# A change to a kernel

A Trainium2 kernel in Tile. Each change is traced through the code before it is run; then its result is given, and at the end why.

## The inputs

From the reference program:

~~~python
D_MODEL = 1024
BATCH = 1
SEQ = 1024
DEPTH = 1
SB_HEADS = 8
SB_HEAD_DIM = 64
SB_WIDTH = SB_HEADS * SB_HEAD_DIM
Q_BLOCK = 128
DN_HEADS = 4
DN_HEAD_DIM = 128
DN_WIDTH = DN_HEADS * DN_HEAD_DIM
CONV_K = 4
CHUNK = 64
N_EXPERTS = 16
N_GROUPS = 4
EXPERTS_PER_GROUP = N_EXPERTS // N_GROUPS
TOP_K = 2
D_EXPERT = 512
ROUTE_BLOCK = 128
DEEPNORM_ALPHA = (2 * DEPTH) ** 0.25
DEEPNORM_BETA = (8 * DEPTH) ** -0.25
LN_EPS = 1e-5
NORM_EPS = 1e-6
PROJ_SPLITS = (SB_WIDTH, SB_WIDTH, SB_WIDTH, DN_WIDTH, DN_WIDTH, DN_WIDTH, DN_WIDTH, DN_HEADS, DN_HEADS, D_MODEL, D_MODEL)
VALUE_COLS = (2, 5)
PROJ_WIDTH = sum(PROJ_SPLITS)
kernel_name = "stickbreak_gdn_gated_hybrid_moe"
_drawn_inputs = setup_inputs
def setup_inputs(seed: int = 0) -> dict:
    key = jax.random.key(seed)
    ks = jax.random.split(key, 20)
    f32 = jnp.float32
    L, D, E, F = DEPTH, D_MODEL, N_EXPERTS, D_EXPERT
    nrm = lambda k, shape: jax.random.normal(k, shape, f32)
    x = nrm(ks[0], (BATCH, SEQ, D))
    col_scale = jnp.concatenate([jnp.full((wd,), DEEPNORM_BETA if i in VALUE_COLS else 1.0, f32) for i, wd in enumerate(PROJ_SPLITS)])
    w_in = nrm(ks[1], (L, D, PROJ_WIDTH)) * (D ** -0.5) * col_scale
    conv_w = nrm(ks[2], (L, CONV_K, 3 * DN_WIDTH)) * (CONV_K ** -0.5)
    a_log = jnp.log(jax.random.uniform(ks[3], (L, DN_HEADS), f32, 1.0, 16.0))
    dt = jnp.exp(jax.random.uniform(ks[4], (L, DN_HEADS), f32, math.log(1e-3), math.log(1e-1)))
    dt_bias = dt + jnp.log(-jnp.expm1(-dt))
    onorm_g = 1.0 + 0.02 * nrm(ks[5], (L, DN_HEAD_DIM))
    w_br_a = nrm(ks[6], (L, SB_WIDTH, D)) * (SB_WIDTH ** -0.5) * DEEPNORM_BETA
    w_br_b = nrm(ks[7], (L, DN_WIDTH, D)) * (DN_WIDTH ** -0.5) * DEEPNORM_BETA
    w_o = nrm(ks[8], (L, D, D)) * (D ** -0.5) * DEEPNORM_BETA
    ln1_g = 1.0 + 0.02 * nrm(ks[9], (L, D))
    ln1_b = 0.01 * nrm(ks[10], (L, D))
    w_router = nrm(ks[11], (D, E)) * (D ** -0.5)
    router_bias = 0.01 * nrm(ks[12], (E,))
    w_gate = nrm(ks[13], (L, E, D, F)) * (D ** -0.5) * DEEPNORM_BETA
    w_up = nrm(ks[14], (L, E, D, F)) * (D ** -0.5) * DEEPNORM_BETA
    w_down = nrm(ks[15], (L, E, F, D)) * (F ** -0.5) * DEEPNORM_BETA
    ln2_g = 1.0 + 0.02 * nrm(ks[16], (L, D))
    ln2_b = 0.01 * nrm(ks[17], (L, D))
    return {"x": x, "w_in": w_in, "conv_w": conv_w, "a_log": a_log, "dt_bias": dt_bias, "onorm_g": onorm_g, "w_br_a": w_br_a, "w_br_b": w_br_b, "w_o": w_o, "ln1_g": ln1_g, "ln1_b": ln1_b, "w_router": w_router, "router_bias": router_bias, "w_gate": w_gate, "w_up": w_up, "w_down": w_down, "ln2_g": ln2_g, "ln2_b": ln2_b}
def setup_inputs(seed=0):
    import zlib
    import numpy as np
    out = dict(_drawn_inputs(seed))
    spreads = {}
    factors = {'onorm_g': 28.582, 'ln1_b': 4.713, 'router_bias': 3.047, 'ln2_g': 8.167, 'ln2_b': 16.442}
    for name, (base, spread) in spreads.items():
        noise = np.random.default_rng([zlib.crc32(name.encode()), seed]).standard_normal(out[name].shape)
        drawn = base * np.exp(spread * noise) if base else spread * noise
        out[name] = __import__('jax').numpy.asarray(drawn.astype(out[name].dtype))
    for name, factor in factors.items():
        out[name] = (out[name] * factor).astype(out[name].dtype)
    return out
~~~

## The kernel

This version passes the check below. Parts that the changes do not touch are left out, as marked.

~~~python
import math
from contextlib import ExitStack
import concourse.bass as bass
import concourse.tile as tile
from concourse import mybir
import concourse._compat as _compat
def _warn_once_fixed(msg, *args, **kwargs):
    kwargs.pop("level", None)
_compat.warn_once_per_call_stack = _warn_once_fixed
_compat.log.warn_once_per_call_stack = _warn_once_fixed
try:
    bass.log.warn_once_per_call_stack = _warn_once_fixed
except Exception:
    pass
FT = mybir.dt.float32
FR = mybir.dt.float32r
BF = mybir.dt.bfloat16
I32 = mybir.dt.int32
AF = mybir.ActivationFunctionType
OP = mybir.AluOpType
AX = mybir.AxisListType
P = 128
D = 1024
S = 1024
NB = S // P
KT = D // P
HA = 8
DA = 64
HB = 4
NE = 16
FE = 512
ALPHA = 2.0 ** 0.25
LN_EPS = 1e-5
NORM_EPS = 1e-6
C_QA, C_KA, C_VA, C_QB, C_KB, C_VB, C_ZB, C_BA, C_GA, C_GB = (
    0, 512, 1024, 1536, 2048, 2560, 3072, 3584, 3592, 4616)
PW = 5640
JUNK = 128
def _free(ap):
    n = 1
    for _, c in ap.ap[1:]:
        n *= c
    return n
def _span(ap):
    pitch, parts = ap.ap[0]
    off = ap.offset if isinstance(ap.offset, int) else 0
    p0, f0 = divmod(off, pitch) if pitch else (0, off)
    lo = hi = f0
    for st, n in ap.ap[1:]:
        d = st * (n - 1)
        lo, hi = lo + min(d, 0), hi + max(d, 0)
    return ap.tensor.name, p0, p0 + parts, lo, hi
class Clock:
    def __init__(self):
        self.eng = {}
        self.acc = {}
    def ready(self, sp, writes_only, eng=None):
        t = 0.0
        for p0, p1, lo, hi, wr, end, e, lat in self.acc.get(sp[0], ()):
            if (wr or not writes_only) and p0 < sp[2] and sp[1] < p1 and lo <= sp[4] and sp[3] <= hi:
                t = max(t, end + (lat if e != eng else 50.0 if e == "V" else 0.0))
        return t
    def op(self, eng, cost, outs, ins, lat=100.0):
        t = self.eng.get(eng, 0.0)
        for a in ins:
            t = max(t, self.ready(a, True, eng))
        for a in outs:
            t = max(t, self.ready(a, False, eng))
        e = t + cost
        self.eng[eng] = e
        for lst, wr in ((ins, False), (outs, True)):
            for n, p0, p1, lo, hi in lst:
                old = self.acc.setdefault(n, [])
                new = (p0, p1, lo, hi, wr)
                old[:] = [o for o in old if o[:5] != new or o[6] != eng][-40:]
                old.append(new + (e, eng, lat))
class Engine:
    def __init__(self, clk, name, real):
        self.clk, self.name, self.real = clk, name, real
    def __getattr__(self, op):
        fn = getattr(self.real, op)
        def call(*args, **kw):
            aps = [a for a in args if isinstance(a, bass.AP)]
            outs = [kw[k] for k in ("out", "accum_out") if isinstance(kw.get(k), bass.AP)]
            ins = [a for k, a in kw.items() if isinstance(a, bass.AP) and k not in ("out", "accum_out")]
            if "out" in kw:
                ins += aps
            else:
                outs.append(aps[0])
                ins += aps[1:]
            o = outs[0] if "out" in kw else aps[0]
            n = max([_free(o)] + [_free(a) for a in ins])
            lat = 100.0
            eng = self.name
            if "dma" in op:
                cost = 128.0 * n * 4 / 330.0 + 150.0
                lat = 1900.0
                if eng == "G":
                    self.clk.eng["G"] = self.clk.eng.get("G", 0.0) + 1000.0
                eng = "D"
            elif eng == "T":
                dt = ins[-1].dtype
                if op == "transpose":
                    cost = 109.0
                elif dt == FR:
                    cost = 0.427 * max(_free(o), 252)
                elif dt == FT:
                    cost = 1.7 * max(_free(o), 126)
                else:
                    cost = 0.427 * max(_free(o), 64)
            elif eng == "V":
                fast = op in ("tensor_scalar", "tensor_copy", "memset")
                cost = 65.0 + n * (0.53 if fast else 1.05)
            elif eng == "A":
                cost = 60.0 + 0.87 * n + (93.0 if len(ins) > 1 or len(outs) > 1 else 0.0)
            else:
                cost = 100.0 + n * (165.0 if kw.get("op") == OP.pow else 2.4 if op == "tensor_tensor" else
                                    4.6 if op == "tensor_scalar" else 1.1)
            self.clk.op(eng, cost, [_span(a) for a in outs], [_span(a) for a in ins], lat)
            return fn(*args, **kw)
        return call
WIDTH = 2
NEW = 15
MANUAL = 0
def build(ctx, tc, x, w_in, conv_w, a_log, dt_bias, onorm_g, w_br_a, w_br_b, w_o, ln1_g, ln1_b,
          w_router, router_bias, w_gate, w_up, w_down, ln2_g, ln2_b, out, dbg=None, stop=None):
    nc = tc.nc
    if MANUAL == 1:
        ctx.enter_context(tc.manual_schedule())
    clk = Clock()
    V, A, G, T, Q = (Engine(clk, n, e) for n, e in (("V", nc.vector), ("A", nc.scalar), ("G", nc.gpsimd),
                                                    ("T", nc.tensor), ("Q", nc.sync)))
    dbg = dbg or {}
    kp = ctx.enter_context(tc.tile_pool(name="consts", bufs=1))
    dp = ctx.enter_context(tc.tile_pool(name="dram", bufs=1, space=bass.MemoryType.DRAM))
    first = ExitStack()
    sp = first.enter_context(tc.tile_pool(name="slots", bufs=43))
    hp = first.enter_context(tc.tile_pool(name="halves", bufs=6))
    tp = first.enter_context(tc.tile_pool(name="small", bufs=3))
    pool = {"ps": first.enter_context(tc.tile_pool(name="psum", bufs=8, space=bass.MemoryType.PSUM))}
    def s4(shape, dt=FT, name="s"):
        return sp.tile(shape, dt, name=name, tag="s4")
    def s2(shape, dt=FT, name="h"):
        return hp.tile(shape, dt, name=name, tag="s2")
    def ps(shape, dt=FT, name="p", tag="ps"):
        return pool[tag].tile(shape, dt, name=name, tag=tag)
    def view(ap, off, dims):
        return bass.AP(tensor=ap.tensor, offset=ap.offset + off, ap=dims)
    def copy(o, i, scale=1.0):
        A.activation(o, i, AF.Copy, scale=scale)
    def lo_part(lo, src, hi):
        V.tensor_tensor(lo, src, hi.bitcast(FT), op=OP.subtract)
    def rsqrt_(o, src, n, mul, eps, post=None):
        t = tp.tile([P, n], FT, name="rs", tag="rs")
        V.tensor_scalar(t, src, mul, eps, op0=OP.mult, op1=OP.add)
        G.tensor_tensor(o, t, mhalf[:, :n], op=OP.pow)
        if post is not None:
            V.tensor_scalar(o, o, post, None, op0=OP.mult)
    jp = kp.tile([P, P], I32, name="jp")
    G.iota(jp, pattern=[[1, P]], base=0, channel_multiplier=-1)
    ident = kp.tile([P, P], FT, name="ident")
    V.tensor_scalar(ident, jp, 0.0, None, op0=OP.is_equal)
    uinc = kp.tile([P, P], FT, name="uinc")
    V.tensor_scalar(uinc, jp, 0.0, None, op0=OP.is_ge)
    lstr = kp.tile([P, P], FT, name="lstr")
    V.tensor_scalar(lstr, jp, 0.0, None, op0=OP.is_lt)
    ustr_b = kp.tile([P, P], BF, name="ustr_b")
    V.tensor_scalar(ustr_b, jp, 0.0, None, op0=OP.is_gt)
    ones = kp.tile([P, P], FT, name="ones")
    V.memset(ones, 1.0)
    ones_b = kp.tile([P, P], BF, name="ones_b")
    V.memset(ones_b, 1.0)
    mhalf = kp.tile([P, 16], FT, name="mhalf")
    V.memset(mhalf, -0.5)
    pidx = kp.tile([P, 1], I32, name="pidx")
    G.iota(pidx, pattern=[[0, 1]], base=0, channel_multiplier=1)
    cidx = kp.tile([P, P], I32, name="cidx")
    G.iota(cidx, pattern=[[1, P]], base=0, channel_multiplier=0)
    lvl = []
    pbi = kp.tile([P, 4], I32, name="pbi")
    pb = kp.tile([P, 4], FT, name="pb")
    ei = s4([P, 4, P], I32, "ei")
    eq = s4([P, 4, P], FT, "eq")
    for i in range(4):
        V.tensor_scalar(pbi[:, i:i + 1], pidx, 4 + i, None, op0=OP.logical_shift_right)
        V.tensor_scalar(ei[:, i, :], cidx, 4 + i, None, op0=OP.logical_shift_right)
    V.tensor_copy(pb, pbi)
    V.tensor_copy(eq, ei)
    for i in range(4):
        V.tensor_scalar(eq[:, i, :], eq[:, i, :], pb[:, i:i + 1], None, op0=OP.is_equal)
    for i in range(3):
        m = kp.tile([P, P], FT, name=f"lvl{i}")
        V.tensor_tensor(m, eq[:, i + 1, :], eq[:, i, :], op=OP.subtract)
        V.tensor_tensor(m, m, uinc, op=OP.mult)
        lvl.append(m)
    bm = kp.tile([P, NB], FT, name="bm")
    V.tensor_copy(bm, eq[:, 0, :].rearrange("p (b s) -> p b s", s=16)[:, :, 0])
    xh = [s4([P, S], FR, f"xh{k}") for k in range(KT)]
    xl = [s4([P, S], FR, f"xl{k}") for k in range(KT)]
    xt = {}
    def x_load(half):
        for b in range(4 * half, 4 * half + 4):
            xt[b] = s4([P, D], FT, "xt")
            Q.dma_start(xt[b], x[0, b * P:(b + 1) * P, :])
    def x_part(half):
        for k in range(KT):
            pt = ps([P, 4, P], name="xT")
            for b in range(4):
                T.transpose(pt[:, b, :], xt[4 * half + b][:, k * P:(k + 1) * P], ident)
            sl = slice(half * 512, half * 512 + 512)
            f = pt.rearrange("p a b -> p (a b)")
            copy(xh[k][:, sl], f)
            lo_part(xl[k][:, sl], f, xh[k][:, sl])
    def split_slot(raw, shape, name):
        h = s4(shape, FR, name + "h")
        copy(h, raw)
        l = s4(shape, FR, name + "l")
        lo_part(l, raw, h)
        return h, l
    def R(*aps):
        return max(clk.ready(_span(a), True) for a in aps)
    def run_jobs(jobs, width, fillers=()):
        jobs = list(jobs)
        active = []
        fill = list(fillers)
        while jobs or active:
            while jobs and len(active) < width:
                active.append([jobs.pop(0), 0.0])
            now = clk.eng.get("T", 0.0)
            pick = next((j for j in active + fill if j[1] <= now), None)
            if pick is None:
                pick = min(active + fill, key=lambda j: j[1])
            try:
                pick[1] = next(pick[0])
            except StopIteration:
                (active if pick in active else fill).remove(pick)
        return fill
    class Weights:
        def __init__(self, order):
            self.order, self.raw, self.ready = list(order), [], []
        def load(self):
            if not self.order:
                return
            c0 = self.order.pop(0)
            raw = s4([P, 1024], FT, "wr")
            if isinstance(c0, int):
                Q.dma_start(raw.rearrange("p (k c) -> p k c", k=KT),
                            view(w_in, c0, [[PW, P], [P * PW, KT], [1, P]]))
            elif c0[0] == "v":
                Q.dma_start(raw.rearrange("p (k c) -> p k c", k=4),
                            view(w_in, C_VA + 256 * c0[1] + 4 * P * PW * c0[2],
                                 [[PW, P], [P * PW, 4], [1, 256]]))
            else:
                for i, wb in enumerate((w_br_a, w_br_b)):
                    Q.dma_start(raw[:, 512 * i:512 * i + 512].rearrange("p (k c) -> p k c", k=4),
                                view(wb, P * c0[1], [[D, P], [P * D, 4], [1, P]]))
            self.raw.append((c0, raw))
        def split(self):
            if self.raw:
                c0, raw = self.raw.pop(0)
                self.ready.append((c0, split_slot(raw, [P, 1024], "w")))
        def get(self, c0):
            if not self.ready:
                if not self.raw:
                    self.load()
                self.split()
            k, hl = self.ready.pop(0)
            assert k == c0, (k, c0)
            return hl
    order = [C_BA]
    for h in range(HB):
# ... lines 272 to 280 left out
    def mm3(pt, lh, ll, rh, rl, first, last):
        T.matmul(pt, lh, rh, start=first, stop=False)
        T.matmul(pt, lh, rl, start=False, stop=False)
        T.matmul(pt, ll, rh, start=False, stop=last)
    def proj(ws, c0, use, mid=None):
        h, l = (t.rearrange("p (k c) -> p k c", k=KT) for t in ws.get(c0))
# ... lines 287 to 301 left out
    cw = kp.tile([P, 4, 12], FT, name="cw")
    cwr = kp.tile([48, P], FT, name="cwr")
# ... lines 304 to 307 left out
    og = kp.tile([P, 1], FT, name="og")
    Q.dma_start(og, view(onorm_g, 0, [[1, P], [1, 1]]))
    dtb = kp.tile([P, HB], FT, name="dtb")
    Q.dma_start(dtb, view(dt_bias, 0, [[0, P], [1, HB]]))
    alg = kp.tile([P, HB], FT, name="alg")
    Q.dma_start(alg, view(a_log, 0, [[0, P], [1, HB]]))
    def sm(name, shape=(P, HB, NB)):
        return kp.tile(list(shape), FT, name=name)
    beta, g, egc, egd, last, negc = (sm(n) for n in ("beta", "g", "egc", "egd", "last", "negc"))
    def job_decay():
# ... lines 318 to 325 left out
        ea = tp.tile([P, HB], FT, name="ea", tag="ea", bufs=1)
# ... lines 327 to 361 left out
    scr1 = [dp.tile([NB, P, 16], FT, name=f"scr1_{h}") for h in range(HB)]
    scr2 = [dp.tile([2, NB, P, 16], FT, name=f"scr2_{h}") for h in range(HB)]
    ob_d = [dp.tile([P, S], FT, name=f"ob_d{h}") for h in range(HB)]
    oa_d = [dp.tile([P, S], FT, name=f"oa_d{p}") for p in range(4)]
# ... lines 366 to 368 left out
        def use(sl, pt):
            copy(u[:, sl], pt)
            A.activation(y[:, sl], pt, AF.Copy, scale=cw[:, 3, tidx:tidx + 1])
# ... lines 372 to 378 left out
    def to_nat(src, half):
        pt = ps([P, 4, P], name="pn")
        for i in range(4):
            T.transpose(pt[:, i, :], src[:, (4 * half + i) * P:(4 * half + i + 1) * P], ident)
        return pt
    def normed(src, post, name, res):
        ss = tp.tile([P, NB], FT, name="ss", tag="ss")
# ... lines 386 to 388 left out
        for half in range(2):
            pt = to_nat(src, half)
            pts.append(pt)
            for c in range(4):
                junk = tp.tile([P, P], FT, name="junk", tag="junk", bufs=2)
                A.activation(junk, pt[:, c, :], AF.Square, accum_out=ss[:, 4 * half + c:4 * half + c + 1])
            yield 0
        rn = tp.tile([P, NB], FT, name="rn", tag="rn")
# ... lines 397 to 403 left out
    def job_gdn(h):
# ... lines 405 to 417 left out
        def back(half, j, n):
            pt = ps([P, 4, P], name="pkT")
            for i in range(4):
                T.transpose(pt[:, i, :], n[:, 4 * half + i, :], ident)
            copy(kq[half][:, :, j, :], pt)
# ... lines 423 to 435 left out
        for half in range(2):
            pt = ps([P, 4, P], name="pgam")
            for i in range(4):
                c = 4 * half + i
                lg = tp.tile([P, P], FT, name="lg", tag="lg", bufs=2)
# ... lines 441 to 448 left out
        at = s4([P, NB, P], FT, "at")
# ... lines 450 to 465 left out
        dc = tp.tile([P, NB, 16], FT, name="dc", tag="dc", bufs=1)
        V.tensor_reduce(dc, tmp.rearrange("p c b s -> p c s b"), axis=AX.X, op=OP.add, negate=True)
        Q.dma_start(scr1[h].rearrange("c p s -> p c s"), dc)
        bt = tp.tile([64, 16, 16], FT, name="bt", tag="bt", bufs=1)
# ... lines 470 to 473 left out
        V.memset(xi, 0.0)
        V.memset(view(xi, 0, [xi.ap[0], [17, 16]]), 1.0)
        tm = tp.tile([64, 16, 16], FT, name="tm", tag="tm", bufs=1)
        for i in range(1, 16):
            w = bt[:, 0:i, i]
            V.tensor_tensor(tm[:, :i, :i], xt_[:, :i, :i], w[:, None, :].to_broadcast([64, i, i]), op=OP.mult)
            V.tensor_reduce(xt_[:, :i, i], tm[:, :i, :i], axis=AX.X, op=OP.add)
            if i % 3 == 0:
                yield R(xi)
# ... lines 483 to 485 left out
        xc = tp.tile([P, 2, NB, 16], FT, name="xc", tag="xc", bufs=1)
# ... lines 487 to 489 left out
        XT = s4([P, NB, P], FT, "XT")
        X = s4([P, NB, P], FT, "X")
        for j, t in ((1, X), (0, XT)):
            V.tensor_tensor(t.rearrange("p c (b s) -> p c b s", s=16),
                            xc[:, j][:, :, None, :].to_broadcast([P, NB, NB, 16]), bmb, op=OP.mult)
        for li, m in enumerate(lvl):
            lt = s4([P, NB, P], FT, "lt")
            V.tensor_tensor(lt, at, m[:, None, :].to_broadcast([P, NB, P]), op=OP.mult)
            yield R(X, lt)
            ys = []
            for half in range(2):
                py = ps([P, 4, P], name="py")
# ... lines 502 to 505 left out
                copy(y, py)
                ys.append(y)
                yield 0 if half == 0 else R(ys[0], XT)
            for half in range(2):
                y = ys[half]
                if half:
                    yield R(y)
                sl = slice(4 * half, 4 * half + 4)
                if li < len(lvl) - 1:
                    pz = ps([P, 4, P], name="pz")
                    for i in range(4):
# ... lines 517 to 528 left out
        for c in range(NB):
            kc = kq[c // 4][:, c % 4]
            y = vo[:, c, :]
            if c:
                pk = ps([P, 2, P], name="pks")
                T.matmul(pk[:, 0, :], kc[:, 0, :], st, start=True, stop=True)
                y = tp.tile([P, P], FT, name="yr", tag="yr")
# ... lines 536 to 541 left out
            vn = tp.tile([P, P], FT, name="vn", tag="vn")
# ... lines 543 to 546 left out
            if c < NB - 1:
                pst = ps([P, P], name="pst")
                T.matmul(pst, kd[:, c, :], vn, start=True, stop=True)
                sn = tp.tile([P, P], FT, name="st", tag="st")
# ... lines 551 to 564 left out
        ss = tp.tile([P, NB], FT, name="ss", tag="ss")
        for c in range(NB):
            junk = tp.tile([P, P], FT, name="junk", tag="junk", bufs=2)
            A.activation(junk, o[:, c, :], AF.Square, accum_out=ss[:, c:c + 1])
        rn = tp.tile([P, NB], FT, name="rn", tag="rn")
# ... lines 570 to 589 left out
    spill = [dp.tile([P, S], FT, name=f"spill{i}") for i in range(HB + 2 * KT)]
    spilled = set()
    def job_fill():
        for i, c0 in enumerate(list(w_fill.order)):
            def use(sl, pt):
                t = s2([P, 512], FT, "sp")
                copy(t, pt)
                Q.dma_start(spill[i][:, sl], t)
            yield from proj(w_fill, c0, use)
            spilled.add(i)
# ... lines 600 to 606 left out
    def job_v(hh):
# ... lines 608 to 612 left out
        for b2 in range(NB // 2):
            vt = s4([P, 2, 4, P], FR, "vst")
            vst[hh, b2] = vt
            pt = ps([P, 2, 4, DA], name="pv")
# ... lines 617 to 630 left out
    def job_att(p):
        kh = [s4([P, S], FR, f"kh{i}") for i in range(2)]
        kl = [s4([P, S], FR, f"kl{i}") for i in range(2)]
        qs = [s4([P, S], FR, f"qs{i}") for i in range(2)]
        def use_k(sl, pt):
            for i in range(2):
                src = pt[64 * i:64 * i + 64]
                own = kh[i][64 * i:64 * i + 64, sl]
                for j in (i, 1 - i):
                    copy(kh[i][64 * j:64 * j + 64, sl], src)
                    lo_part(kl[i][64 * j:64 * j + 64, sl], src, own)
        def use_q(sl, pt):
            for i in range(2):
                src = pt[64 * i:64 * i + 64]
                own = qs[i][64 * i:64 * i + 64, sl]
                copy(own, src)
                lo_part(qs[i][64 * (1 - i):64 * (1 - i) + 64, sl], src, own)
# ... lines 648 to 653 left out
        def stage_a(u):
            i2, hd = u
            for tb in (2 * i2, 2 * i2 + 1):
# ... lines 657 to 659 left out
                for s0 in range(0, n, 512):
                    w = min(512, n - s0)
                    pz = ps([P, 512], name="pz")
                    lq = qs[hd][:, tb * P:(tb + 1) * P]
                    T.matmul(pz[:, :w], lq, kh[hd][:, s0:s0 + w], start=True, stop=False)
                    T.matmul(pz[:, :w], lq, kl[hd][:, s0:s0 + w], start=False, stop=True)
                    A.activation(kt[:, s0:s0 + w], pz[:, :w], AF.Sigmoid, scale=-0.125)
                    A.activation(bt[:, s0:s0 + w], pz[:, :w], AF.Sigmoid, scale=0.125)
# ... lines 668 to 676 left out
        def stage_b(u):
            i2, hd = u
            a = [am.pop((u, j)) for j in range(2)]
            hh, hl = divmod(2 * p + hd, 4)
            po = ps([P, 2 * P], name="po")
            pend = None
            def av(hi, lo, jp):
                vt = vst[hh, jp][:, :, hl, :]
                for part in (hi, lo):
                    for sb in range(2):
                        lst_ = jp == i2 and part is lo and sb == 1
                        if jp == i2 and sb == 1:
                            T.matmul(po[:, P:], vt[:, sb, :], part[:, 256:384], start=False, stop=lst_)
                        else:
                            T.matmul(po, vt[:, sb, :], part[:, 256 * sb:256 * sb + 256],
                                     start=(jp == 0 and part is hi and sb == 0), stop=lst_)
            for jp in range(i2 + 1):
# ... lines 694 to 704 left out
                w = 384 if jp == i2 else 512
                hi = s2([P, 512], FR, "ahi")
                lo = s2([P, 512], FR, "alo")
                copy(hi[:, :w], pt[:, :w])
                lo_part(lo[:, :w], pt[:, :w], hi[:, :w])
# ... lines 710 to 717 left out
            t = tp.tile([P, 2 * P], FT, name="osum", tag="osum", bufs=2)
# ... lines 719 to 739 left out
    mg_d = dp.tile([KT, P, S], FT, name="mg_d")
    oh, ol = [None] * 8, [None] * 8
    woh, wol = [], []
    def load_o(i):
        raw = s4([P, S], FT, "oraw")
        Q.dma_start(raw, oa_d[i] if i < 4 else ob_d[i - 4])
        oh[i], ol[i] = split_slot(raw, [P, S], "o")
    def load_g(d):
        sg = []
        for i in range(2):
            t = s4([P, S], FT, "sg")
            Q.dma_start(t, spill[HB + 2 * d + i])
            sg.append(t)
        return sg
    def load_wo(k):
        raw = s4([P, D], FT, "woraw")
        Q.dma_start(raw, w_o[0, k * P:(k + 1) * P, :])
        a, b = split_slot(raw, [P, D], "wo")
        woh.append(a)
        wol.append(b)
# ... lines 760 to 790 left out
    lst = dp.tile([NE * S, 2], FT, name="lst")
    h_d = dp.tile([S + JUNK, D], FT, name="h_d")
    acc_d = dp.tile([S + JUNK, D], FT, name="acc_d")
    BIG = 1.0e30
    wr = kp.tile([P, KT, NE], FT, name="wr_")
    rc = kp.tile([P, 3, NE], FT, name="rc")
    rb, cw1, bw1 = (rc[:, i] for i in range(3))
    io16 = kp.tile([P, NE], FT, name="io16")
    ebase = kp.tile([P, NE], FT, name="ebase")
    tokid = kp.tile([P, NB], FT, name="tokid")
    ohs = kp.tile([P, NB + 1, NE], BF, name="ohs")
    cnt = kp.tile([1, NE], I32, name="cnt")
    gs8 = kp.tile([P, 2, 8], FT, name="gs8")
    lnp = kp.tile([P, 2, KT], FT, name="lnp")
    def route_consts():
# ... lines 806 to 809 left out
        G.iota(io16, pattern=[[1, NE]], base=0, channel_multiplier=0, allow_small_or_imprecise_dtypes=True)
        G.iota(ebase, pattern=[[S, NE]], base=0, channel_multiplier=0, allow_small_or_imprecise_dtypes=True)
        G.iota(tokid, pattern=[[P, NB]], base=0, channel_multiplier=1, allow_small_or_imprecise_dtypes=True)
# ... lines 813 to 817 left out
        Q.dma_start(acc_d[S:, :], z)
        li = s4([P, P, 2], FT, "linit")
        V.memset(li, 0.0)
        G.iota(li[:, :, 0], pattern=[[1, P]], base=S, channel_multiplier=0, allow_small_or_imprecise_dtypes=True)
        Q.dma_start(lst.rearrange("(p s) c -> p (s c)", p=P), li.rearrange("p s c -> p (s c)"))
        t = s4([P, KT, NE], FT, "wrb")
        for k in range(KT):
# ... lines 825 to 831 left out
    def bcast_row(src):
        t = s4([P, D], FT, "row")
        Q.dma_start(t, view(src, 0, [[0, P], [1, D]]))
        return t
    mixp = {}
    def job_wo():
        mt = {}
        def load_m(tb):
            raw = s4([P, KT, P], FT, "mraw")
            h = s4([P, KT, P], FR, "mh")
            l = s4([P, KT, P], FR, "ml")
            mt[tb] = (h, l)
            for k0, k1 in ((0, 7), (7, 8)) if tb < 2 else ((0, 8),):
                Q.dma_start(raw[:, k0:k1, :], view(mg_d, tb * P + k0 * P * S, [[S, P], [P * S, k1 - k0], [1, P]]))
                copy(h[:, k0:k1, :], raw[:, k0:k1, :])
                lo_part(l[:, k0:k1, :], raw[:, k0:k1, :], h[:, k0:k1, :])
        def acc(tb, half, k, pt):
            h, l = mt[tb]
            mm3(pt, h[:, k, :], l[:, k, :], woh[k][:, 512 * half:512 * half + 512],
                wol[k][:, 512 * half:512 * half + 512], k == 0, k == KT - 1)
# ... lines 852 to 867 left out
            for half in range(2):
                for k in range(KT):
                    acc(tb, half, k, pt[half])
                    if half and k == KT - 1:
                        mixp[tb] = pt
                    yield 0
    def job_post(tb, g1, b1):
        while tb not in mixp:
            yield clk.eng["T"] + 300.0
        xt = s4([P, D], FT, "xres")
        Q.dma_start(xt, x[0, tb * P:(tb + 1) * P, :])
        hx = s4([P, D], FT, "hx")
        hT = s4([P, KT, P], FT, "hT")
        sw = tp.tile([P, 8], FT, name="lnw", tag="lnw")
        w = tp.tile([P, 10, NE], FT, name="rw", tag="rw", bufs=2)
        sc = tp.tile([P, 32], FT, name="rsc", tag="rsc", bufs=2)
        for half in range(2):
            sl = slice(512 * half, 512 * half + 512)
            V.scalar_tensor_tensor(hx[:, sl], xt[:, sl], ALPHA, mixp[tb][half], op0=OP.mult, op1=OP.add,
                                   accum_out=sw[:, half:half + 1])
        V.tensor_scalar(sw[:, 2:3], sw[:, 0:1], sw[:, 1:2], -1.0 / D, op0=OP.add, op1=OP.mult)
        A.activation(xt, hx, AF.Square, bias=sw[:, 2:3], accum_out=sw[:, 3:4])
        rs = sw[:, 4:5]
        rsqrt_(rs, sw[:, 3:4], 1, 1.0 / D, LN_EPS)
        yield R(hx)
        for half in range(2):
            pt = ps([P, 4, P], name="phT")
            for i in range(4):
                k = 4 * half + i
                T.transpose(pt[:, i, :], hx[:, k * P:(k + 1) * P], ident)
            if half:
                copy(hT[:, 4:, :], pt)
            else:
                V.tensor_copy(hT[:, :4, :], pt)
            yield 0 if half == 0 else R(hT)
        pl = ps([P, NE], name="plog")
        for k in range(KT):
            T.matmul(pl, hT[:, k, :], wr[:, k, :], start=(k == 0), stop=(k == KT - 1))
        ex, sel, ms, pos, lg = (w[:, i] for i in range(5))
        oh2 = w[:, 5:7]
        V.scalar_tensor_tensor(lg, cw1, sw[:, 2:3], pl, op0=OP.mult, op1=OP.add)
        V.scalar_tensor_tensor(lg, lg, rs, bw1, op0=OP.mult, op1=OP.add)
        V.tensor_reduce(sc[:, 0:1], lg, axis=AX.X, op=OP.max, negate=True)
        A.activation(ex, lg, AF.Exp, bias=sc[:, 0:1], accum_out=sc[:, 1:2])
        V.reciprocal(sc[:, 2:3], sc[:, 1:2])
        V.scalar_tensor_tensor(sel, ex, sc[:, 2:3], rb, op0=OP.mult, op1=OP.add)
        sv = sel.rearrange("p (g a b) -> p g a b", g=4, a=2)
        hi = w[:, 7, 0:8].rearrange("p (g a) -> p g a", g=4)
        lo = w[:, 7, 8:16].rearrange("p (g a) -> p g a", g=4)
        V.tensor_tensor(hi, sv[:, :, :, 0], sv[:, :, :, 1], op=OP.max)
        V.tensor_tensor(lo, sv[:, :, :, 0], sv[:, :, :, 1], op=OP.min)
        m1, m2, m3 = (w[:, 8, 4 * i:4 * i + 4] for i in range(3))
        gs = gs8[:, tb % 2]
        V.tensor_tensor(m2, hi[:, :, 0], hi[:, :, 1], op=OP.min)
        V.tensor_tensor(m3, lo[:, :, 0], lo[:, :, 1], op=OP.max)
        V.tensor_tensor(m1, hi[:, :, 0], hi[:, :, 1], op=OP.max)
        V.tensor_tensor(m2, m2, m3, op=OP.max)
        V.tensor_tensor(gs[:, 0:4], m1, m2, op=OP.add)
        ix = tp.tile([P, 8], mybir.dt.uint32, name="ix", tag="ix")
        V.max(sc[:, 8:16], gs)
        V.max_index(ix, sc[:, 8:16], gs)
        V.tensor_copy(sc[:, 3:4], ix[:, 0:1])
        V.tensor_scalar(m1, io16[:, 0:4], sc[:, 3:4], -BIG, op0=OP.not_equal, op1=OP.mult)
        V.tensor_tensor(ms.rearrange("p (g e) -> p g e", g=4), sel.rearrange("p (g e) -> p g e", g=4),
                        m1[:, :, None].to_broadcast([P, 4, 4]), op=OP.add)
        ix2 = tp.tile([P, 8], mybir.dt.uint32, name="ix2", tag="ix2")
        V.max(sc[:, 16:24], ms)
        V.max_index(ix2, sc[:, 16:24], ms)
        V.tensor_copy(sc[:, 4:6], ix2[:, 0:2])
        for j in range(2):
            V.tensor_scalar(oh2[:, j], io16, sc[:, 4 + j:5 + j], None, op0=OP.is_equal)
        ohb = tp.tile([P, NE], BF, name="ohb", tag="ohb")
        V.tensor_tensor(ohb, oh2[:, 0], oh2[:, 1], op=OP.add)
        yield R(ohb)
        pp_ = ps([P, NE], name="ppos")
        T.matmul(pp_, ustr_b, ohb, start=True, stop=False)
        T.matmul(pp_, ones_b, ohs[:, tb, :], start=False, stop=True)
        V.tensor_tensor(ohs[:, tb + 1, :], ohs[:, tb, :], ohb, op=OP.add)
        jk = w[:, 9]
        for j in range(2):
            V.scalar_tensor_tensor(jk, oh2[:, j], 1.0, ex, op0=OP.mult, op1=OP.mult,
                                   accum_out=sc[:, 24 + j:25 + j])
        V.tensor_tensor(pos, pp_, ebase, op=OP.add)
        for j in range(2):
            V.scalar_tensor_tensor(jk, oh2[:, j], 1.0, pos, op0=OP.mult, op1=OP.mult,
                                   accum_out=sc[:, 26 + j:27 + j])
        ri = tp.tile([P, 2], I32, name="ri", tag="ri")
        V.tensor_copy(ri, sc[:, 26:28])
        V.tensor_tensor(sc[:, 28:29], sc[:, 24:25], sc[:, 25:26], op=OP.add)
        V.reciprocal(sc[:, 28:29], sc[:, 28:29])
        pair = tp.tile([P, 2, 2], FT, name="pair", tag="pair")
        V.tensor_scalar(pair[:, :, 1], sc[:, 24:26], sc[:, 28:29], None, op0=OP.mult)
        V.tensor_copy(pair[:, :, 0], tokid[:, tb:tb + 1].to_broadcast([P, 2]))
        for j in range(2):
            st = G.indirect_dma_start(out=lst, out_offset=bass.IndirectOffsetOnAxis(ap=ri[:, j:j + 1], axis=0),
                                      in_=pair[:, j, :], in_offset=None)
            for o_ in scat if MANUAL != 1 else ():
                tc.declare_no_dep(st.ins, o_.ins, reason="slots of other tokens")
            scat.append(st)
        V.tensor_scalar(hx, hx, sw[:, 2:3], rs, op0=OP.add, op1=OP.mult)
        V.tensor_tensor(hx, hx, g1, op=OP.mult)
        V.tensor_tensor(hx, hx, b1, op=OP.add)
        Q.dma_start(h_d[tb * P:(tb + 1) * P, :], hx)
        copy(xt, hx, ALPHA)
        Q.dma_start(acc_d[tb * P:(tb + 1) * P, :], xt)
        if "h" in dbg:
            Q.dma_start(dbg["h"][tb], hx)
        if tb == NB - 1:
            pc = ps([P, NE], name="pcnt")
            T.matmul(pc, ones_b, ohs[:, NB, :], start=True, stop=True)
            V.tensor_copy(cnt, pc[:1, :])
            if "cnt" in dbg:
                Q.dma_start(dbg["cnt"], cnt)
        yield 0
    scat = []
    for f in left:
        run_jobs([f[0]], 1)
    for i in range(8):
        load_o(i)
    run_jobs([job_merge(d) for d in range(KT)], 1)
    if stop == "merge":
        first.close()
        return
    route_consts()
    g1 = bcast_row(ln1_g)
    b1 = bcast_row(ln1_b)
    run_jobs([job_post(tb, g1, b1) for tb in range(NB)] + [job_wo()], NB + 1)
    if stop == "route":
        first.close()
        return
    first.close()
    if MANUAL == 2:
        ctx.enter_context(tc.manual_schedule())
    for t in ("pa", "pb"):
        pool[t] = ctx.enter_context(tc.tile_pool(name="psum_" + t, bufs=4, space=bass.MemoryType.PSUM))
    mp = ctx.enter_context(tc.tile_pool(name="moe", bufs=2, reuse_waits="tile"))
    tp = mp
    BUFS = {"er": 4, "ewh": NEW, "ewl": NEW, "xeh": 3, "xel": 3, "xg": 3, "ys": 2, "hid": 2, "hidh": 2, "hidl": 2}
    def mt_(tag, dt=FT, shape=(P, 1024)):
        return mp.tile(list(shape), dt, name=tag, tag=tag, bufs=BUFS[tag])
    ew = {}
    eraw = {}
    todo = [(e, i) for e in range(NE) for i in range(12)]
    epos = [0, 0]
    def e_ahead():
        if epos[0] < len(todo):
            e, i = todo[epos[0]]
            epos[0] += 1
            raw = mt_("er")
            if i < 8:
                fh, gu, kh = i // 4, (i // 2) % 2, i % 2
                Q.dma_start(raw.rearrange("p (k c) -> p k c", k=4),
                            view(w_up if gu else w_gate, (e * D + 4 * kh * P) * FE + 256 * fh,
                                 [[FE, P], [P * FE, 4], [1, 256]]))
            else:
                Q.dma_start(raw, w_down[0, e, (i - 8) * P:(i - 7) * P, :])
            eraw[e, i] = raw
    def e_split():
        if epos[1] < len(todo):
            if epos[1] == epos[0]:
                e_ahead()
            k = todo[epos[1]]
            raw = eraw.pop(k)
            h, l = mt_("ewh", FR), mt_("ewl", FR)
            copy(h, raw)
            lo_part(l, raw, h)
            ew[k] = (h, l)
            epos[1] += 1
            e_ahead()
    for _ in range(4):
        e_ahead()
    l2 = mp.tile([NE, 2 * P, 2], FT, name="l2", tag="ys", bufs=BUFS["ys"])
    Q.dma_start(l2.rearrange("e s c -> e (s c)"), view(lst, 0, [[2 * S, NE], [1, 4 * P]]))
    while epos[1] < 12:
        e_split()
    pt = ps([P, 2, 2, NE], name="pl2", tag="pb")
    for blk in range(2):
        for j in range(2):
            T.transpose(pt[:, blk, j, :], l2[:, blk * P:(blk + 1) * P, j], ident[:NE, :NE])
    idx = kp.tile([P, 2, NE], I32, name="idx")
    A.activation(idx, pt[:, :, 0, :], AF.Copy)
    wsl = kp.tile([P, 2, NE], FT, name="wsl")
    A.activation(wsl, pt[:, :, 1, :], AF.Copy)
    def gather(ix):
        t = mt_("xg")
        G.indirect_dma_start(out=t, out_offset=None, in_=h_d,
                             in_offset=bass.IndirectOffsetOnAxis(ap=ix, axis=0))
        return t
    def x_prep(t, tag):
        h = mt_("xeh", FR, (P, KT, P))
        l = mt_("xel", FR, (P, KT, P))
        for half in range(2):
            pt = ps([P, 4, P], name="pxe", tag=tag)
            for i in range(4):
                k = 4 * half + i
                T.transpose(pt[:, i, :], t[:, k * P:(k + 1) * P], ident)
            sl = slice(4 * half, 4 * half + 4)
            copy(h[:, sl, :], pt)
            lo_part(l[:, sl, :], pt, h[:, sl, :])
        return h, l
    def expert_block(e, xs, ix, wslot, fill, tag):
        h, l = xs
        hid = mt_("hid", FT, (P, FE))
        th = mt_("hidh", FR, (P, 4, P))
        tl = mt_("hidl", FR, (P, 4, P))
        def up(fh):
            pt = ps([P, 2, 256], name="pgu", tag=tag)
            for i in range(2):
                for k in range(KT):
                    wh, wl = (t[:, 256 * (k % 4):256 * (k % 4) + 256] for t in ew[e, 4 * fh + 2 * i + k // 4])
                    mm3(pt[:, i, :], h[:, k, :], l[:, k, :], wh, wl, k == 0, k == KT - 1)
                    if k % 4 == 3 and (i == 0 or k == 3):
                        fill()
            sl = slice(256 * fh, 256 * fh + 256)
            A.activation(hid[:, sl], pt[:, 0, :], AF.Silu)
            V.tensor_tensor(hid[:, sl], hid[:, sl], pt[:, 1, :], op=OP.mult)
            fill()
        def tr(fh):
            pt = ps([P, 2, P], name="phd", tag=tag)
            for i in range(2):
                f = 2 * fh + i
                T.transpose(pt[:, i, :], hid[:, f * P:(f + 1) * P], ident)
            sl = slice(2 * fh, 2 * fh + 2)
            copy(th[:, sl, :], pt)
            lo_part(tl[:, sl, :], pt, th[:, sl, :])
        up(0)
        up(1)
        tr(0)
        py = [ps([P, 512], name="pdn", tag=tag) for _ in range(2)]
        for f in range(4):
            for half in range(2):
                sl = slice(512 * half, 512 * half + 512)
                wh, wl = ew[e, 8 + f]
                mm3(py[half], th[:, f, :], tl[:, f, :], wh[:, sl], wl[:, sl], f == 0, f == 3)
            if f == 0:
                tr(1)
            fill()
        ys = mt_("ys")
        for half in range(2):
            A.activation(ys[:, 512 * half:512 * half + 512], py[half], AF.Copy, scale=wslot)
        G.indirect_dma_start(out=acc_d, out_offset=bass.IndirectOffsetOnAxis(ap=ix, axis=0),
                             in_=ys, in_offset=None, compute_op=OP.add)
    def nop():
        pass
    xs = x_prep(gather(idx[:, 0, 0:1]), "pa")
    xg1 = gather(idx[:, 1, 0:1])
    for e in range(NE):
        c = nc.values_load(cnt[:, e:e + 1], min_val=0, max_val=S)
        nxt = [gather(idx[:, blk, e + 1:e + 2]) for blk in range(2)] if e + 1 < NE else None
        with tc.If(c > P):
            expert_block(e, x_prep(xg1, "pb"), idx[:, 1, e:e + 1], wsl[:, 1, e:e + 1], nop, "pb")
            with tc.If(c > 2 * P):
                with tc.For_i(2, (c + (P - 1)) // P, 1) as b:
                    lp = tp.tile([P, 2], FT, name="lp", tag="lp", bufs=1)
                    Q.dma_start(lp, lst[bass.ds(e * S + b * P, P), :])
                    li = tp.tile([P, 1], I32, name="li", tag="li", bufs=1)
                    V.tensor_copy(li, lp[:, 0:1])
                    expert_block(e, x_prep(gather(li), "pb"), li, lp[:, 1:2], nop, "pb")
        n = [0]
        def fill():
            n[0] += 1
            if e + 1 < NE:
                e_split()
                if n[0] == 6:
                    nxt[0] = x_prep(nxt[0], "pa")
        expert_block(e, xs, idx[:, 0, e:e + 1], wsl[:, 0, e:e + 1], fill, "pa")
        if e + 1 < NE:
            xs, xg1 = nxt
    g2 = mt_("er")
    b2 = mt_("er")
    for t, src in ((g2, ln2_g), (b2, ln2_b)):
        Q.dma_start(t, view(src, 0, [[0, P], [1, D]]))
    ts = []
    for tb in range(NB):
        t = mt_("ewh" if tb % 2 else "ewl")
        Q.dma_start(t, acc_d[tb * P:(tb + 1) * P, :])
        ts.append(t)
    for tb, t in enumerate(ts):
        sw = tp.tile([P, 8], FT, name="lnw", tag="lnw")
        junk = mt_("xeh" if tb % 2 else "xel")
        A.activation(junk, t, AF.Copy, accum_out=sw[:, 0:1])
        V.tensor_scalar(sw[:, 2:3], sw[:, 0:1], -1.0 / D, None, op0=OP.mult)
        A.activation(junk, t, AF.Square, bias=sw[:, 2:3], accum_out=sw[:, 3:4])
        V.scalar_tensor_tensor(t, t, sw[:, 2:3], g2, op0=OP.add, op1=OP.mult)
        rsqrt_(sw[:, 4:5], sw[:, 3:4], 1, 1.0 / D, LN_EPS)
        V.scalar_tensor_tensor(junk, t, sw[:, 4:5], b2, op0=OP.mult, op1=OP.add)
        Q.dma_start(out[0, tb * P:(tb + 1) * P, :], junk)
_INS = ['x', 'w_in', 'conv_w', 'a_log', 'dt_bias', 'onorm_g', 'w_br_a', 'w_br_b', 'w_o', 'ln1_g', 'ln1_b',
        'w_router', 'router_bias', 'w_gate', 'w_up', 'w_down', 'ln2_g', 'ln2_b']
def kernel(**inputs):
    import numpy as np
    import concourse.bacc as bacc
    from concourse.bass_utils import run_bass_kernel_spmd
    nc = bacc.Bacc("TRN2", target_bir_lowering=False, num_devices=1)
    arrays, args = {}, []
    for name in _INS:
        a = np.ascontiguousarray(inputs[name])
        arrays[f"in_{name}_dram"] = a
        args.append(nc.dram_tensor(f"in_{name}_dram", a.shape, mybir.dt.from_np(a.dtype),
                                   kind="ExternalInput").ap())
    args.append(nc.dram_tensor("out_0_dram", (1, S, D), FT, kind="ExternalOutput").ap())
    with tile.TileContext(nc) as tc:
        with ExitStack() as ctx:
            build(ctx, tc, *args)
    r = run_bass_kernel_spmd(nc, [arrays], core_ids=[0])
    return r.results[0]["out_0_dram"]
~~~

## The check

Each version is built for the chip and then run in the instruction-level simulator with its race detector on. The run must end, and the outputs must be finite and agree with the reference within bounds. A version can fail by a data race, a semaphore race, a deadlock, NaN or inf, wrong values, a read of memory that it has not written, or a refusal by the build. The simulator fills memory that was never written with NaN and refuses most reads of bytes that still belong to an earlier tile. Tile gives a tile its slot at its first write; tiles of one tag take their slots in the order in which the code first writes them, while other ready work may be reordered; a deadlock over slots is found when the kernel is built.

## Change 1, to the kernel above

~~~diff
--- before.py
+++ after.py
@@ -121,7 +121,7 @@
         return call
 WIDTH = 2
 NEW = 15
-MANUAL = 0
+MANUAL = 2
 def build(ctx, tc, x, w_in, conv_w, a_log, dt_bias, onorm_g, w_br_a, w_br_b, w_o, ln1_g, ln1_b,
           w_router, router_bias, w_gate, w_up, w_down, ln2_g, ln2_b, out, dbg=None, stop=None):
     nc = tc.nc
~~~

### Trace

1. The diff has one hunk: `MANUAL = 0` becomes `MANUAL = 2`. The printed lines read `MANUAL` in three places: the test at the top of `build`, the `declare_no_dep` loop in `job_post`, and the test after the last `first.close()`. No shape, tag, index or `bufs` value changes.

2. `if MANUAL == 1:` is false for 0 and for 2, so the first phase is traced as before. `for o_ in scat if MANUAL != 1 else ():` yields `scat` for both values, so the same edges between scatters into `lst` are dropped. Any use of `MANUAL` in the left-out lines cannot be seen.

3. `if MANUAL == 2: ctx.enter_context(tc.manual_schedule())` now fires. The pools `psum_pa`, `psum_pb` (4 slots each) and `moe`, the expert loop and the final norm are all traced inside it. The Trainium skill does not say what `manual_schedule` does. By its name, written order replaces the scheduler's order. The phase contains no `then_inc` or `wait_ge`, so all waits still come from Tile. The question to test is whether written order ever writes a tile whose slot is freed only by a later instruction.

4. Tag `er`, 4 slots. The prologue loads raws 0–3. Each `e_split` reads raw k (`copy(h, raw)`, `lo_part(l, raw, h)`) and then calls `e_ahead()`, which loads raw k+4. That load needs raw k's slot, and raw k's readers are written just above it. `g2` and `b2` come after the last split.

5. Tags `ewh` and `ewl`, `NEW = 15` slots each. The prologue splits 12 tiles, (0,0) to (0,11), leaving 3 free. Fills per main block: `up` fills at i=0,k=3, at i=0,k=7, at i=1,k=3 and at its end, so 4 each and 8 for both; the down loop adds 4. The total of 12 matches `range(12)`. Fill n writes tile 12+n, which needs n−3 tiles of expert e released. Index `4*fh + 2*i + k//4` is last read as follows:
   - fills 1–4: 1, 2, 3, 4 done (need 1 at fill 4);
   - fills 5–8: 5, 6, 7, 8 done (need 2–5);
   - fills 9–12: 9 to 12 done (need 6–9).
   The `tc.If` readers of `ew[e, ·]` are written before the main block. The same count holds for e=7. At e=15 `fill` splits nothing. Supply leads demand at every fill.

6. Tag `xg`, 3 slots. Gather G0 is consumed at once by `x_prep`; G1 is `xg1`. At e=0, `nxt` writes G2 and G3, so G1, G2 and G3 are live: exactly 3. G3 needs G0's slot, and G0's transposes are written earlier. The inner `gather(li)` is a fourth tile and needs G1's slot. G1's only reader is `x_prep(xg1, "pb")`, in the outer `If` before the loop. That release lies inside a still-open conditional, but it precedes the write in written order. At e=1 the new pair needs the slots of G1 or the inner tile, and of G2 (read at `n[0] == 6`); all were read earlier.

7. Tags `xeh` and `xel`, 3 slots. `xs` stays live across the `If`, whose two `x_prep` calls add two tiles: 3. At fill 6, `xs` and the new pair are live, with the `If` tiles finished. In the tail, four `junk` tiles per tag pass through 3 slots. The fourth waits on an earlier `Q.dma_start(out[...], junk)`.

8. PSUM tag `pa`, 4 slots. `up(0)` holds A until its `Silu` and multiply. `up(1)` opens B; fill 6 (i=0, k=7) adds two `pxe` tiles, evacuated by `copy` and `lo_part` right there: 3 live at most. `tr(0)`'s tile is read at once. At f=0 both `py` tiles are open and `tr(1)` adds a third. The `py` pair's slots are freed by the `scale=wslot` copies. Tag `pb` runs the same sequence with `nop`, after `pl2` is read into `idx` and `wsl`. No bank is claimed ahead of its release.

9. Tag `ys`, 2 slots: `l2` is read by the four transposes before any `ys` write. Outside the `For_i`, each `ys` after the first two waits on the scatter two back. `hid`, `hidh` and `hidl` use one tile per block against 2 slots. The tail's eight `ts` loads put 4 tiles on each 15-slot tag.

10. DRAM ordering. The `compute_op=OP.add` scatters into `acc_d` and the tail's `Q.dma_start(t, acc_d[...])` need completion waits, since the Trainium skill (DMA: Bandwidth & Descriptors) states that a shared queue does not order two DMAs. `acc_d`, `h_d` and `lst` are `dp.tile` tiles, and the only `declare_no_dep` printed pairs scatters of the first phase. The tracked edges therefore remain in the source. Each `nc.values_load(cnt...)` follows the write of `cnt` in `job_post`.

11. Weighing. Arithmetic, operands and space are unchanged, which leaves no route to NaN, wrong values or an unwritten read. In written order every slot wait points backwards. The tightest access is the inner `gather(li)` with `xg` full; `x_prep(xg1, "pb")` written before it closes it. The residual risk is a build-time deadlock or refusal from `manual_schedule` around `If`/`For_i`, which the printed lines do not show. The version should pass.

Verdict before the run: it passes the check (chance of passing: 77 in 100).

### Result

The version deadlocked.

~~~text
DeadlockException: Deadlock detected!
Tile xg_9911 (needed by I-9710, BassTileConditionalBlock from kernel.py::1117) is waiting for a slot of tag 'xg' (without tag= or offset=, a tile's tag is its name) of pool 'moe' (bufs=3); all of that tag's slots are held by xg_9684, xg_9702, xg_9706.
If the tiles on a line above must be live at the same time, raise bufs= for their tag or give some of them another tag.
  line 1169, in kernel: with tile.TileContext(nc) as tc:
~~~

## Trying a fix

The message says that `xg_9911`, needed by the conditional block I-9710, waits for an `xg` slot while `xg_9684`, `xg_9702` and `xg_9706` hold all 3. By its place in the code, `xg_9911` is the inner `gather(li)`; the holders are `xg1` and the two `nxt` gathers at e=0. Step 6 counted these four but let `x_prep(xg1, "pb")` free a slot first. That read lies inside the outer `tc.If`, which is scheduled as one unit, so its release cannot serve a slot the block needs on entry. The `nxt` tiles are read only after the block. `MANUAL = 2` likely fixed those reads behind it. A repair that keeps these tiles in tag `xg` must leave one slot free on entry. Moving `nxt` below the `If` does so, where a fourth slot would cost 4 KiB per partition.

~~~diff
--- before.py
+++ after.py
@@ -1114,5 +1114,4 @@
     for e in range(NE):
         c = nc.values_load(cnt[:, e:e + 1], min_val=0, max_val=S)
-        nxt = [gather(idx[:, blk, e + 1:e + 2]) for blk in range(2)] if e + 1 < NE else None
         with tc.If(c > P):
             expert_block(e, x_prep(xg1, "pb"), idx[:, 1, e:e + 1], wsl[:, 1, e:e + 1], nop, "pb")
@@ -1124,4 +1123,5 @@
                     V.tensor_copy(li, lp[:, 0:1])
                     expert_block(e, x_prep(gather(li), "pb"), li, lp[:, 1:2], nop, "pb")
+        nxt = [gather(idx[:, blk, e + 1:e + 2]) for blk in range(2)] if e + 1 < NE else None
         n = [0]
         def fill():
~~~

On entry to the block only `xg1` is live, so the inner gather fits. After it the two `nxt` tiles find free slots, and fill 6 still comes after them. For `xeh` and `xel`, `xs` plus the block's two tiles make exactly 3; `ys` and the `hid` tags need 2 of 2. No space is added. The remaining risk is a second slot or semaphore fault in the conditional that this deadlock hid; a pass is more likely. Chance of passing: 80 in 100.

The patched version passed the check.

The run confirms that moving the two `nxt` gathers below the `tc.If` ends the slot deadlock; no second fault showed. The patched version was not run on a chip. It cures the fault and keeps `MANUAL = 2`. It gives up having the next expert's gathers written ahead of the conditional. Raising `BUFS["xg"]` to 4 is another place to mend, untested for space.

## Why change 1 failed

Tile schedules a `tc.If` and all inside it as one unit. A tile first written inside is therefore charged to the block, and an outside tile whose reader is inside still holds its slot when the block asks for one. The message bears this out by naming the block as the waiter. The same lines pass under `MANUAL = 0`; the freedom to reorder was likely what protected them, but no run shows how.

On a chip. The build stops while the instructions are being ordered, so no program exists and nothing reaches a chip.

The trace in hindsight. Step 6 had the count right: "exactly 3", with `gather(li)` a fourth. It closed wrongly: "That release lies inside a still-open conditional, but it precedes the write in written order." It assumed without checking that a slot held by a tile from outside the block can pass to a tile inside it.

Step 11 repeated the error ("every slot wait points backwards") and said the printed lines do not show the risk. Their nesting does show it. Steps 5 and 7 hold: the patched version leaves those counts as they were and passes.

To carry over. When a Tile region with `tc.If` blocks is switched to `manual_schedule`, count per tag the tiles written before a block and read inside or after it, plus the tiles first written inside it (at most `bufs` of them). If that exceeds `bufs` and some of those tiles are read only after the block, as the `nxt` tiles were here, a reader inside the same block does not free a slot in time.
